# A change to a kernel

A Trainium2 kernel in raw Bass. Each change is traced through the code before it is run; then its result is given, and at the end why.

## The inputs

From the reference program:

~~~python
D_MODEL = 1024
BATCH = 1
SEQ = 512
DEPTH = 2
DEC_BATCH = 1
DEC_SEQ = 64
PAST_LEN = 256
CHUNK = 64
N_MIXERS = 2
N_LAYERS_A = (DEPTH + 1) // 2
N_LAYERS_B = DEPTH // 2
HEAD_DIM = 64
N_HEADS_A = 16
N_KV_A = 4
GQA_REP = N_HEADS_A // N_KV_A
N_IDX_HEADS = 8
IDX_DIM = 64
IDX_ROPE_DIM = 32
TOPK_CAP = 256
N_HEADS_B = 16
D_FF = -(-8 * D_MODEL // (3 * 256)) * 256
ROPE_THETA = 10000.0
QBLOCK = 128
EPS = 1e-6
FORGET_BIAS_MEAN = 3.0
A_WIDTHS = (N_HEADS_A * HEAD_DIM, N_KV_A * HEAD_DIM, N_KV_A * HEAD_DIM, N_IDX_HEADS * IDX_DIM, IDX_DIM, N_IDX_HEADS)
A_IN = sum(A_WIDTHS)
B_INNER = N_HEADS_B * HEAD_DIM
B_WIDTHS = (B_INNER, B_INNER, B_INNER, B_INNER, N_HEADS_B)
B_IN = sum(B_WIDTHS)
kernel_name = "dsa_fox_streaming_encoder_step"
_drawn_inputs = setup_inputs
def setup_inputs(seed: int = 0) -> dict:
    key = jax.random.key(seed)
    ks = jax.random.split(key, 24)
    def nrm(k, shape, s):
        return jax.random.normal(k, shape, jnp.float32) * s
    d = D_MODEL
    return {
        "x_prompt": nrm(ks[0], (BATCH, SEQ, d), 1.0),
        "x_sample": nrm(ks[1], (DEC_BATCH, DEC_SEQ, d), 1.0),
        "cache_a_k": nrm(ks[2], (N_LAYERS_A, DEC_BATCH, PAST_LEN, N_KV_A, HEAD_DIM), 1.0),
        "cache_a_v": nrm(ks[3], (N_LAYERS_A, DEC_BATCH, PAST_LEN, N_KV_A, HEAD_DIM), 1.0),
        "cache_a_kidx": nrm(ks[4], (N_LAYERS_A, DEC_BATCH, PAST_LEN, IDX_DIM), 1.0),
        "cache_b_k": nrm(ks[5], (N_LAYERS_B, DEC_BATCH, PAST_LEN, N_HEADS_B, HEAD_DIM), 1.0),
        "cache_b_v": nrm(ks[6], (N_LAYERS_B, DEC_BATCH, PAST_LEN, N_HEADS_B, HEAD_DIM), 1.0),
        "cache_b_logf": jax.nn.log_sigmoid(FORGET_BIAS_MEAN + nrm(ks[7], (N_LAYERS_B, DEC_BATCH, PAST_LEN, N_HEADS_B), 1.0)),
        "c_prompt": nrm(ks[8], (BATCH, d), 1.0),
        "c_sample": nrm(ks[9], (DEC_BATCH, d), 1.0),
        "w_ada": nrm(ks[10], (DEPTH, d, 6 * d), 0.5 * d ** -0.5),
        "b_ada": nrm(ks[11], (DEPTH, 6 * d), 0.01),
        "g_mix": 1.0 + nrm(ks[12], (DEPTH, d), 0.02),
        "g_ffn": 1.0 + nrm(ks[13], (DEPTH, d), 0.02),
        "w_in_a": nrm(ks[14], (N_LAYERS_A, d, A_IN), d ** -0.5),
        "w_out_a": nrm(ks[15], (N_LAYERS_A, N_HEADS_A * HEAD_DIM, d), (N_HEADS_A * HEAD_DIM) ** -0.5),
        "w_in_b": nrm(ks[16], (N_LAYERS_B, d, B_IN), d ** -0.5),
        "b_forget": FORGET_BIAS_MEAN + nrm(ks[17], (N_LAYERS_B, N_HEADS_B), 0.1),
        "w_out_b": nrm(ks[18], (N_LAYERS_B, B_INNER, d), B_INNER ** -0.5),
        "w_ffn_in": nrm(ks[19], (DEPTH, d, 2 * D_FF), d ** -0.5),
        "w_ffn_out": nrm(ks[20], (DEPTH, D_FF, d), D_FF ** -0.5),
        "w_ada_final": nrm(ks[21], (d, 2 * d), 0.5 * d ** -0.5),
        "b_ada_final": nrm(ks[22], (2 * d,), 0.01),
        "g_final": 1.0 + nrm(ks[23], (d,), 0.02),
    }
def setup_inputs(seed=0):
    import zlib
    import numpy as np
    out = dict(_drawn_inputs(seed))
    spreads = {}
    factors = {'cache_b_k': 4.822,
     'cache_b_v': 3.725,
     'cache_b_logf': 8.0,
     'b_ada': 3.345,
     'g_mix': 2.806,
     'g_ffn': 7.159,
     'b_ada_final': 4.275,
     'g_final': 3.028}
    for name, (base, spread) in spreads.items():
        noise = np.random.default_rng([zlib.crc32(name.encode()), seed]).standard_normal(out[name].shape)
        drawn = base * np.exp(spread * noise) if base else spread * noise
        out[name] = __import__('jax').numpy.asarray(drawn.astype(out[name].dtype))
    for name, factor in factors.items():
        out[name] = (out[name] * factor).astype(out[name].dtype)
    return out
~~~

## The kernel

This version passes the check below. Parts that the changes do not touch are left out, as marked.

~~~python
from contextlib import ExitStack
import numpy as np
import concourse.bass as bass
from concourse import mybir
from concourse.alu_op_type import AluOpType as ALU
F32 = mybir.dt.float32
F32R = mybir.dt.float32r
BF16 = mybir.dt.bfloat16
ACT = mybir.ActivationFunctionType
ds = bass.ds
P = 128
D = 1024
NP_, NS = 512, 64
TOK = NP_ + NS
HALF = TOK // 2
NB = 2 * P
PAST = 256
NK = NP_ + PAST + NS
HD = 64
KT = D // P
NQT = NP_ // P
PAIRS = 8
NG = 4
# ... lines 24 to 33 left out
OFF = [0, 128, 384, 768]
SOFF = 1280
U_KIW = 0
# ... lines 37 to 104 left out
K_HALF = (K_F0[0], K_F0[1], K_F1[0], K_F1[1])
ROW = (0, 1, 2, 5, 6, 7)
# ... lines 107 to 118 stand in the diff
T_LFO = T_B0 + 2
T_B = T_B0 + 5
ACT_N0, ACT_N1, ACT_N2, ACT_OB, ACT_N3 = 0, KT, 3 * KT, 5 * KT, 6 * KT
def norm_count(nz, h=0):
    return 2 * nz + h if nz else 1
# ... lines 124 to 132 stand in the diff
    pos = np.concatenate([np.arange(NP_), PAST + np.arange(NS)]).astype(np.float32)
    ident = np.eye(P, dtype=np.float32)
    tri = np.where(np.arange(P)[None, :] <= np.arange(P)[:, None], 0.0, NEG).astype(np.float32)
    out = [ident, tri]
# ... lines 137 to 151 left out
def encoder_step(nc, i, o):
    ctx = ExitStack()
    with ctx:
        def sem(name):
            return ctx.enter_context(nc.semaphore(name))
        def sb(name, shape, dt=F32, scope=ctx):
            return scope.enter_context(nc.sbuf_tensor(name, shape, dt))
# ... lines 159 to 167 left out
        ident, tri = consts[:, 0:P], consts[:, P:2 * P]
# ... lines 169 to 172 left out
        gains = sb("gains", [P, 40])
# ... lines 174 to 176 left out
        mods = sb("mods", [P, 112, 2])
        mulA = sb("mulA", [P, 5, KT, 2])
        bias_f = sb("bias_f", [16, 1])
        negmax = sb("negmax", [P, 4, 3])
        rowsum = sb("rowsum", [P, 4, 3])
        rinv = sb("rinv", [P, 4, 3])
        top8 = sb("top8", [P, 4, 8])
# ... lines 184 to 193 stand in the diff
        y_tok = sb("y_tok", [P, 10, 512], scope=s)
        sb("norm_pad", [P, 2 * HT * TOK + 2 * TOK - KT * TOK - 10 * 512], scope=s)
        sq = sb("sq", [P, 2, TOK], scope=s)
        ssq = sb("ssq", [P, TOK], scope=s)
        root = sb("root", [P, 6], scope=s)
# ... lines 199 to 237 left out
        kiT = sb("kiT", [P, NK], scope=a)
# ... lines 239 to 248 left out
        kc_in = sb("kc_in", [P, 2, NG, 2, HD], scope=b)
        kic_in = sb("kic_in", [P, 2, 2, HD], scope=b)
# ... lines 251 to 301 left out
        lin = ctx.enter_context(nc.psum_tensor("lin", [P, 2, 2, 512], F32))
        S = ctx.enter_context(nc.psum_tensor("S", [P, 2, 512], F32))
        T = ctx.enter_context(nc.psum_tensor("T", [P, 512], F32))
        O = ctx.enter_context(nc.psum_tensor("O", [P, 512], F32))
        y_bank = [T[:, :], O[:, :], lin[:, 0, 0, :], lin[:, 0, 1, :], lin[:, 1, 0, :], lin[:, 1, 1, :]]
        S2, T2, R = lin[:, 1, :, :], lin[:, 0, 0, :], lin[:, 0, 1, :]
        cum_dram = nc.dram_tensor("cum_dram", [16, NK], F32, kind="Internal").ap()
# ... lines 309 to 314 stand in the diff
        mm_done, mm_half, res_done = sem("mm_done"), sem("mm_half"), sem("res_done")
# ... lines 316 to 322 left out
        cs_zero, cs_done, ones_done = sem("cs_zero"), sem("cs_done"), sem("ones_done")
        t_ready, t_free = sem("t_ready"), sem("t_free")
        muls_step = sem("muls_step")
        sq_done, ssq_done, ss_done, root_done = sem("sq_done"), sem("ssq_done"), sem("ss_done"), sem("root_done")
# ... lines 327 to 396 left out
            return 16 * sum(len(perm_blocks(v)[0]) for v in units)
# ... lines 398 to 405 stand in the diff
            sp.dma_start(rows1[120:128, :], i["c_sample"].rearrange("b (r p) -> (b r) p", p=P)).then_inc(rows_in, 16)
# ... lines 407 to 413 stand in the diff
                    sp.wait_ge(act_ready, ACT_N0 + KT)
                sp.dma_start(ada_slot(n), ada_src(n // KT, n % KT)).then_inc(ada_in[n % 4], 16)
            def sum_load(k):
# ... lines 417 to 427 left out
                rows = slice(kt * P, (kt + 1) * P)
                src = i["w_ada"][1, rows, row * D:(row + 1) * D] if row < 6 else \
                    i["w_ada_final"][rows, (row - 6) * D:(row - 5) * D]
                sp.dma_start(sum_raw(k), src).then_inc(sum_in[k % 4], 16)
            def mid_load(r, kt, it=0, guard=None):
                if guard is not None:
                    sp.wait_ge(mid_acc, 4 * it + guard)
                sp.dma_start(ada_raw[:, r, :], i["w_ada"][1, ds(kt * P, P), MID:MID + 2 * D]).then_inc(mid_in[r], 16)
            def ada_src(b, kt):
                rows = slice(kt * P, (kt + 1) * P)
# ... lines 438 to 451 stand in the diff
                sp.dma_start(ada0_slot(kt), ada_src(0, kt)).then_inc(ada0_in[kt], 16)
# ... lines 453 to 468 left out
                w_load(U_QI + j, wa[:, 1536 + j * P:1536 + (j + 1) * P], KT, P)
# ... lines 470 to 476 stand in the diff
              .then_inc(const_in, 16)
            sp.dma_start(v4[:, 4:6, :], i["cache_a_v"][0, 0].rearrange("(t p) g d -> p t (g d)", p=P))\
# ... lines 479 to 484 stand in the diff
            rope_swap(U_QI)
# ... lines 486 to 618 left out
        def _(pe):
            def lin_part(u, part, kt, m, hi, lo, it=0, per=0, ready=None, some=None, at=None):
# ... lines 621 to 623 left out
                    steps = steps[a * kt // 4:b * kt // 4]
                if some is not None:
# ... lines 626 to 631 stand in the diff
                    if (p, t) == (1, 0):
                        pe.wait_ge(wlo_sem(u), per * it + lo_count(u))
# ... lines 634 to 637 left out
                    for h in range(2):
                        tok = slice(h * HALF, (h + 1) * HALF)
                        last = nc.tensor.matmul(lin_u(u)[0:m, tok], w, (lo if p == 2 else hi)[:, at(t) if at else t, tok],
# ... lines 641 to 643 left out
            def half_part(u, h, kt, m, hi, lo, steps, base=None, count=False):
                tok = half_tok(h)
# ... lines 646 to 697 left out
            def t_use(n, it=0, per=0):
                if n >= 1:
                    pe.wait_ge(t_free, per * it + n)
# ... lines 701 to 728 left out
            def sum_transpose(hb):
                pe.wait_ge(ada_row_done, 4 + hb)
                t_use(T_H[hb])
                for c in range(4):
                    last = nc.tensor.transpose(T[:, c * 64:(c + 1) * 64], ada_row[0:64, c * P:(c + 1) * P],
                                               ident[0:64, 0:64])
                last.then_inc(t_ready, 1)
            def ada_transpose(b, t):
                pe.wait_ge(ada_row_done, b + 1)
                t_use(t)
                for c in range(4):
# ... lines 740 to 783 stand in the diff
                last.then_inc(ss_done, 1)
            def norm_spread(nz, h=0):
                pe.wait_ge(rstd_done, norm_count(nz, h))
                for t in norm_tiles(nz, h):
                    out = S[:, 1, t * P:(t + 1) * P] if t < 4 else S[:, 0, P:2 * P]
# ... lines 789 to 801 stand in the diff
                    for t in (range(4) if e == 0 else (4,)):
                        w = P if t < 4 else NS
                        last = nc.tensor.transpose(T[0:w, (t % 4) * P:(t % 4 + 1) * P],
                                                   src[:, t * P:t * P + w], ident)
                    last.then_inc(t_ready, 1)
            def idx_unit(n):
# ... lines 808 to 814 left out
                rows, tok, keys, nk = ((P, qt * P, 0, (qt + 1) * P) if qt else (NS, NP_, NP_, PAST + NS))
# ... lines 816 to 821 left out
            def kiw_tokens():
                pe.wait_ge(rope_done, 1)
                t_use(T_KIW)
                for t in range(5):
                    w = P if t < 4 else NS
                    kcol = t * P if t < 4 else NP_ + PAST
                    nc.tensor.transpose(T[0:w, t * 72:t * 72 + 64], kiT[0:64, kcol:kcol + w], ident[0:64, 0:64])
                    last = nc.tensor.transpose(T[0:w, t * 72 + 64:t * 72 + 72], vTb[64:72, t * P:t * P + w],
                                               ident[64:72, 64:72])
# ... lines 831 to 833 left out
            for j, u in enumerate((U_QI + 2, U_QI + 3, U_K, U_K + 1)):
                for c in range(4):
                    lin_part(u, None, KT, P, act_hi, act_lo, some=LIN_STEPS[6 * c:6 * c + 6])
                    if j == 0 and c == 0:
                        kiw_tokens()
# ... lines 839 to 844 stand in the diff
            pe.wait_ge(rope_done, rope_of(U_K) + 1)
            token_major(kR, T_K0)
# ... lines 847 to 853 left out
            token_major(kR, T_K0 + 2)
# ... lines 855 to 904 left out
            def pv_unit(k, n, pair, t, it, per, tper, pT, pTs, vS, split, so_col=0):
                pe.wait_ge(t_free, tper * it + t + 1)
# ... lines 907 to 957 left out
            def pva_unit(n):
                k, pair = n % 4, n // 4
                pe.wait_ge(t_free, T_A + n + 1)
# ... lines 961 to 964 left out
                for e in range(2):
                    nc.tensor.matmul(R[64 * e:64 * e + 64, k * P:(k + 1) * P], rinv[:, k, e:e + 1].broadcast_to([P, 64]),
                                     ident, start=True, stop=True)
# ... lines 968 to 988 left out
            lin_part(U_Q + PAIRS - 1, 1, KT, P, act_hi, act_lo)
            lin_part(U_Q + PAIRS - 1, 2, KT, P, act_hi, act_lo)
            ada_transpose(2, T_ADA2)
            pe.wait_ge(lin_free[(U_OA - 1) % 2], free_count(U_OA - 1))
            pe.wait_ge(cache_in, 16 * 7)
            for n in range(4 * PAIRS):
                if n + 2 < 4 * PAIRS:
                    s_wait(n + 2)
                    sa_unit(n + 2)
# ... lines 998 to 1091 left out
            def k_tokens(half, par, kp, t, it=0, tper=0, per=0):
# ... lines 1093 to 1102 left out
                nc.tensor.transpose(T[0:NS, 0:P], kS_b[:, par, NP_ + PAST:NK], ident).then_inc(t_ready, 1)
# ... lines 1104 to 1185 left out
            norm_sums(4, 1)
# ... lines 1187 to 1192 left out
        def _(act):
            A = nc.scalar.activation
            def split_hi(u, n, it=0, per=0):
                act.wait_ge(raw_in[u % 2], 16 * ((per // 2) * it + u // 2 + 1))
# ... lines 1197 to 1216 stand in the diff
                for kt in range(KT):
                    act.wait_ge(y_done, kt + 1)
                    for c0, c1, st in ((0, NP_, 0), (NP_, TOK, 1)):
                        last = A(act_hi[:, kt, c0:c1], fo[:, kt, c0:c1], ACT.Identity, bias=mods[:, SHIFT[0] + kt, st:st + 1])
                    last.then_inc(acthi_done, 1)
            def square_half(nz, m, h):
                act.wait_ge(res_done, 4 * (nz - 1) + 2 * h + m - KT + 3)
                act.wait_ge(ssq_done, ssq_base(nz) + m)
                tok = half_tok(h)
                A(sq[:, m % 2, tok], x[:, m, tok], ACT.Square).then_inc(sq_done, 1)
            def root_half(nz, h):
                act.wait_ge(ss_done, norm_count(nz, h))
                cols = slice(0, 2) if h == 0 else slice(2, 5)
                A(root[:, cols], S[:, 0, cols], ACT.Sqrt, scale=1.0 / D, bias=eps[:, 0:1]).then_inc(root_done, 1)
# ... lines 1231 to 1236 left out
            def norm_halves(nz, u, cols):
                square_half(nz, KT - 2, 0)
                square_half(nz, KT - 1, 0)
                A(root[:, 5:6], eps[:, 0:1], ACT.Sqrt)
# ... lines 1241 to 1248 left out
            def ada_evac(b):
                act.wait_ge(ada_used, KT * (b + 1) if b < 3 else 3 * KT + b - 2)
# ... lines 1251 to 1260 stand in the diff
                r = rope_of(u)
# ... lines 1262 to 1264 left out
                rows = 64 if u == U_KIW else P
                last = A(rawb[0:rows, r % 2, :], lin_u(u)[0:rows, :], ACT.Copy)
# ... lines 1267 to 1269 left out
            def v_evac(u):
                act.wait_ge(mm_done, u + 1)
                if u == U_V:
                    act.wait_ge(t_ready, T_KIW + 1)
                else:
                    act.wait_ge(t_ready, T_V0 + 2)
# ... lines 1276 to 1284 left out
            def token_major_evac(dst, cols, t0):
                act.wait_ge(t_ready, t0 + 1)
                A(dst[:, 0:4, cols], T[:, :].rearrange("p (t c) -> p t c", t=4), ACT.Copy).then_inc(t_free, 1)
                row = 4 if dst is kout else 6
                act.wait_ge(t_ready, t0 + 2)
                A(dst[0:NS, row, cols], T[0:NS, 0:P], ACT.Copy).then_inc(t_free, 1)
            def idx_relu(n):
                qt = 3 - n % 4
                rows, nk = (P, (qt + 1) * P) if qt else (NS, PAST + NS)
# ... lines 1294 to 1296 left out
                A(rel[0:rows, n % 2, :, 0:nk], S[0:rows, :, 0:nk], ACT.Relu).then_inc(rel_done, 1)
# ... lines 1298 to 1303 left out
            A(kiT[64:P, NP_ + PAST:NK], kiT[0:64, NP_ + PAST:NK], ACT.Copy).then_inc(kidup_done, 1)
            for j in range(4):
# ... lines 1306 to 1308 left out
                if j == 0:
                    act.wait_ge(t_ready, T_KIW + 1)
# ... lines 1311 to 1314 left out
                    A(wi_t[0:NS, 4, :], Tk[0:NS, 4, 64:72], ACT.Copy, scale=(NIDX * HD) ** -0.5).then_inc(t_free, 1)
# ... lines 1316 to 1323 left out
            act.wait_ge(t_free, T_KIW + 1)
# ... lines 1325 to 1334 left out
            act.wait_ge(t_free, T_V0 + 4)
# ... lines 1336 to 1346 left out
            def exp_unit(k, n, it, per, pr, ps):
                act.wait_ge(max_done, per * it + n + 1)
                for e in range(2):
                    buf = probs(pr, k, e)
                    last = A(buf, buf, ACT.Exp, scale=-1.0, bias=negmax[:, k, e:e + 1],
                             accum_out=rowsum[:, k, e:e + 1])
                if k == 0:
                    last = A(ps[:, :], ps[:, :], ACT.Exp, scale=-1.0, bias=negmax[:, 0, 2:3],
                             accum_out=rowsum[:, 0, 2:3])
                last.then_inc(exp_done, 1)
            def pT_evac(k, t, n, it, per, tper, pT):
# ... lines 1358 to 1360 left out
                if k == 0:
                    A(pT[:, :, 0:P], T[:, 0:2 * P].rearrange("p (e c) -> p e c", e=2), ACT.Copy).then_inc(t_free, 1)
                else:
                    A(pT[:, 0, 0:(k + 1) * P], T[:, 0:(k + 1) * P], ACT.Copy).then_inc(t_free, 1)
# ... lines 1365 to 1391 left out
            def sum_evac(hb):
                act.wait_ge(ada_used, 3 * KT + hb + 1)
                act.wait_ge(t_ready, (T_H[hb - 1] if hb else T_ADA2) + 1)
# ... lines 1395 to 1509 left out
            A(eb[:, :], eb[:, :], ACT.Exp, scale=-1.0).then_inc(lf_act, 1)
# ... lines 1511 to 1519 left out
            def g_evac(par, u, it=0, per=0):
                act.wait_ge(mm_done, per * it + u + 1)
                A(gsig[:, par, :], lin_u(u), ACT.Exp, scale=-1.0).then_inc(lin_free[u % 2], 1)
            def k_tokens_evac(par, pair, t, sent, it=0, tper=0):
# ... lines 1524 to 1526 left out
                A(kout_b[:, 0:4, :], T[:, :].rearrange("p (t c) -> p t c", t=4), ACT.Copy).then_inc(t_free, 1)
                act.wait_ge(t_ready, tper * it + t + 2)
                A(kout_b[0:NS, 4, :], T[0:NS, 0:P], ACT.Copy)
                A(kS_b[:, par, NP_:NP_ + PAST], T[:, P:3 * P], ACT.Copy).then_inc(t_free, 1)
                act.wait_ge(t_free, tper * it + t + 2)
# ... lines 1532 to 1536 left out
            def v_tokens_evac(par, pair, t, it=0, tper=0):
                act.wait_ge(t_ready, tper * it + t + 1)
                A(vS_b[:, par, 0:3, :], T[:, 0:3 * P].rearrange("p (t c) -> p t c", t=3), ACT.Copy).then_inc(t_free, 1)
                act.wait_ge(t_ready, tper * it + t + 2)
                A(vS_b[:, par, 3, :], T[:, 0:P], ACT.Copy)
                A(vS_b[0:NS, par, 6, :], T[0:NS, P:2 * P], ACT.Copy).then_inc(t_free, 1)
                act.wait_ge(t_free, tper * it + t + 2)
# ... lines 1544 to 1561 left out
            A(lf_tok[0:NS, 4, :], T[0:NS, 64:80], ACT.Copy).then_inc(t_free, 1)
            act.wait_ge(t_free, T_LFO + 1)
# ... lines 1564 to 1622 left out
        def _(pool):
# ... lines 1624 to 1626 left out
                TT(w_lo[:, u % 2, 0:n], w_raw[:, u % 2, 0:n], w_hi[:, u % 2, 0:n].bitcast(F32), ALU.subtract)\
                    .then_inc(wlo_pool, 1)
# ... lines 1629 to 1650 stand in the diff
            def rope(u):
                r = rope_of(u)
# ... lines 1653 to 1658 left out
                TT(par, par, tables[:, 1, :], ALU.mult).then_inc(rope_step, 1)
                TT(raw, raw, tables[:, 0, :], ALU.mult).then_inc(rope_step, 1)
                steps[0] += 2
                pool.wait_ge(rope_step, steps[0])
                if u < U_V:
                    dst = kR[:, :]
                    if u == U_K + 1:
                        pool.wait_ge(kdup_done, 1)
                        pool.wait_ge(t_ready, T_K0 + 2)
                else:
                    dst = qo[:, u - U_Q, :]
                TT(dst, raw, par, ALU.add).then_inc(rope_done, 1)
# ... lines 1671 to 1761 left out
        def _(dve):
            V = nc.vector
            muls = [0]
# ... lines 1765 to 1767 left out
            V.tensor_copy(ident_b[:, :], ident)
            V.tensor_copy(tri_b[:, :], tri)
            dve.wait_ge(t_ready, 1)
            V.tensor_copy(vecs[:, :], T[:, 0:P]).then_inc(t_free, 1)
            dve.wait_ge(t_ready, 2)
# ... lines 1773 to 1788 stand in the diff
                                T[:, :].rearrange("p (c j s) -> p j c s", c=4, j=4)[:, :, :, 0:2],
                                vecs[:, 16 * b:16 * b + 16].rearrange("p (j c a) -> p j c a", j=4, a=1)
# ... lines 1791 to 1803 stand in the diff
                return V.scalar_tensor_tensor(fo[:, kt, c0:c1], x[:, kt, c0:c1], mulA[:, nz, kt, st:st + 1], r,
                                              ALU.mult, ALU.mult)
            def low_part(nz, kt, c0, c1, st):
                return V.scalar_tensor_tensor(act_lo[:, kt, c0:c1], fo[:, kt, c0:c1], mods[:, SHIFT[nz] + kt, st:st + 1],
                                              act_hi[:, kt, c0:c1].bitcast(F32), ALU.add, ALU.subtract)
            SAMPLE = (NP_, TOK, 1, S[:, 0, 2 * P - NS:2 * P])
            def norm0():
                dve.wait_ge(root_done, 1)
                V.reciprocal(rstd[:, :], root[:, 0:5]).then_inc(rstd_done, 1)
                ada_mods(0, T_ADA0)
                multiplier(0, T_ADA0)
                dve.wait_ge(rstd_spread, 1)
                parts = ((0, NP_, 0, S[:, 1, :]), SAMPLE)
# ... lines 1817 to 1825 left out
            def recip_half(nz, h):
                dve.wait_ge(root_done, norm_count(nz, h))
                cols = slice(0, 2) if h == 0 else slice(2, 5)
                V.reciprocal(rstd[:, cols], root[:, cols]).then_inc(rstd_done, 1)
            def half_parts(h):
                return ((0, NB, 0, S[:, 1, 0:NB]),) if h == 0 else ((NB, NP_, 0, S[:, 1, NB:NP_]), SAMPLE)
            def scale_half(nz, h):
                dve.wait_ge(rstd_spread, norm_count(nz, h))
# ... lines 1834 to 1837 left out
            def low_half(nz, act_base, h, first, end):
                for kt in range(first, end):
                    dve.wait_ge(acthi_done, act_base + KT * h + kt + 1)
                    for c0, c1, st, _ in half_parts(h):
# ... lines 1842 to 1847 stand in the diff
                    dve.wait_ge(const_in, 32)
                dve.wait_ge(perm_in[r % 2], perm_value(u))
                rows = 64 if u == U_KIW else P
                raw, par = rawb[0:rows, r % 2, :], permb[0:rows, r % 2, :]
                V.tensor_tensor(par, par, tables[0:rows, 3, :], ALU.mult).then_inc(ropev_step, 1)
                V.tensor_tensor(raw, raw, tables[0:rows, 2, :], ALU.mult).then_inc(ropev_step, 1)
                dve.wait_ge(ropev_step, 2 * r + 2)
                if u == U_KIW:
                    V.tensor_tensor(kiT[0:64, 0:NP_], raw[:, 0:NP_], par[:, 0:NP_], ALU.add)
                    V.tensor_tensor(kiT[0:64, NP_ + PAST:NK], raw[:, NP_:TOK], par[:, NP_:TOK], ALU.add)\
                        .then_inc(rope_done, 1)
                else:
                    V.tensor_tensor(qiT[:, u - U_QI, :], raw, par, ALU.add).then_inc(rope_done, 1)
            def score_sum(n):
                qt, j = 3 - n % 4, n // 4
                rows, tt, off, nk = (P, qt, OFF[qt], (qt + 1) * P) if qt else (NS, 4, SOFF, PAST + NS)
                dve.wait_ge(rel_done, n + 1)
                dst = sc[0:rows, off:off + nk]
                for e in range(2):
                    w = wi_t[0:rows, tt, 2 * j + e:2 * j + e + 1]
                    if j == 0 and e == 0:
                        V.tensor_scalar(dst, rel[0:rows, n % 2, 0, 0:nk], w, None, ALU.mult).then_inc(sc_step, 1)
                    else:
                        dve.wait_ge(sc_step, 2 * n + 1 if e else 2 * (n - 4) + 2)
                        V.scalar_tensor_tensor(dst, rel[0:rows, n % 2, e, 0:nk], w, dst, ALU.mult, ALU.add)\
                            .then_inc(sc_step, 1)
            for u in range(U_KIW, U_QI + 2):
                rope_idx(u)
# ... lines 1876 to 1881 stand in the diff
                    ada_mods(1, T_ADA1)
# ... lines 1883 to 1887 left out
            tiles = [(P, OFF[qt], (qt + 1) * P) for qt in (3, 2, 1)] + [(NS, SOFF, PAST + NS)]
            def top_round(use, base, it):
                m = len(use)
                for c, (rows, off, nk) in enumerate(use):
                    V.max(top8[0:rows, c, :], sc[0:rows, off:off + nk]).then_inc(top_step, 1)
# ... lines 1893 to 1904 left out
            V.tensor_scalar(sc[0:NS, SOFF:], sc[0:NS, SOFF:], TAKEN, NEG, ALU.not_equal, ALU.mult).then_inc(mask_done, 1)
# ... lines 1906 to 1933 left out
            def pT_evac(k, t, n, it, per, tper, pT, pTs):
# ... lines 1935 to 1937 left out
                if k == 0:
                    V.tensor_copy(pTs[:, 0:2, :], T[:, 0:2 * P].rearrange("p (b c) -> p b c", b=2))
                    V.tensor_copy(pTs[0:NS, 2, :], T[0:NS, 2 * P:3 * P]).then_inc(t_free, 1)
                else:
                    V.tensor_copy(pT[:, 1, 0:(k + 1) * P], T[:, 0:(k + 1) * P]).then_inc(t_free, 1)
# ... lines 1943 to 1961 left out
            def out_a(n):
# ... lines 1963 to 1970 left out
                if k == 3:
                    dve.wait_ge(o_copied, 2 * pair + 2)
                    V.tensor_tensor(qo[:, pair, 0:NP_], qo[:, pair, 0:NP_], R, ALU.mult).then_inc(o_free, 1)
            dve.wait_ge(kdup_done, 2)
            dve.wait_ge(t_ready, T_V0 + 4)
# ... lines 1976 to 2028 left out
            def half_sum(k):
# ... lines 2030 to 2034 left out
                for e in range(2):
                    if kt == 0:
                        V.tensor_scalar(acc[:, e, :], sum_raw(k), cs_w[:, 0, e:e + 1], None, ALU.mult).then_inc(ada_acc, 1)
                    else:
                        dve.wait_ge(ada_acc, 2 * k - 1 + e)
                        V.scalar_tensor_tensor(acc[:, e, :], sum_raw(k), cs_w[:, kt, e:e + 1], acc[:, e, :],
                                               ALU.mult, ALU.add).then_inc(ada_acc, 1)
            def mid_sum(r, e, pair, it):
# ... lines 2043 to 2045 left out
                V.scalar_tensor_tensor(acc_mid[:, e, :], ada_raw[:, r, :],
                                       cs_w[:, ds(pair, 1), e:e + 1].rearrange("p a c -> p (a c)"),
                                       acc_mid[:, e, :], ALU.mult, ALU.add).then_inc(mid_acc, 1)
            def sum_mods(hb):
                dve.wait_ge(t_ready, T_H[hb] + 1)
                m0 = 48 + 8 * hb
                V.tensor_tensor(mods[:, m0:m0 + 8, :].rearrange("p (j c) s -> p j c s", j=2),
                                T[:, 0:256].rearrange("p (c j s) -> p j c s", c=4, j=2)[:, :, :, 0:2],
                                vecs[:, m0:m0 + 8].rearrange("p (j c a) -> p j c a", j=2, a=1)
                                .broadcast_to([P, 2, 4, 2]), ALU.add).then_inc(t_free, 1)
# ... lines 2056 to 2077 left out
            def shift_steps(layer, nz):
                d, shift = dsh[:, layer, :, :], SHIFT[nz]
                V.tensor_tensor(d[:, :, 0:1], mods[:, shift:shift + 4, 1:2], mods[:, shift:shift + 4, 0:1], ALU.subtract)
                V.tensor_tensor(d[:, :, 1:3], mods[:, shift + 4:shift + 8, :], mods[:, shift:shift + 4, :], ALU.subtract)\
                    .then_inc(muls_step, 1)
                muls[0] += 1
                dve.wait_ge(muls_step, muls[0])
# ... lines 2085 to 2141 left out
            def combine(n, which):
# ... lines 2143 to 2159 left out
                V.tensor_tensor(out, in0, in1, ALU.add).then_inc(sv_step, 1)
            def gate_pair(n):
                dve.wait_ge(sg_done, 2 * n + 2)
                dve.wait_ge(sv_step, step(n, S_C21))
                V.tensor_tensor(hP, hP, Z[:, 2:4, :].rearrange("p a c -> p (a c)"), ALU.mult).then_inc(hf_done, 1)
# ... lines 2165 to 2197 left out
            def ffn_stage(layer, nz, gate, collect, sums, k0):
                u0, base, n0 = U_IN[layer], 2 * HT * layer, layer * N_ALL
                def full_gate(t, cut=HALF):
# ... lines 2201 to 2203 left out
                    V.tensor_tensor(hf[:, :], sg[:, :], lin_u(u + 1, cut), ALU.mult).then_inc(lin_free[(u + 1) % 2], 1)
# ... lines 2205 to 2209 left out
                def first_sums(n):
                    dve.wait_ge(t_free, T_ADA3 if n < N_A else T_H[(0, 5, 6)[half_of(n) - 1]] + 1)
# ... lines 2212 to 2259 left out
            V.tensor_copy(lfs[:, 0:PAST], T[0:16, 0:PAST]).then_inc(t_free, 1)
            chain(V.tensor_copy(lfs[:, PAST:], lb[:, NP_:TOK]))
            dve.wait_ge(t_free, T_LF + 1)
# ... lines 2263 to 2271 left out
            def gate(par, u, it=0, per=0):
                dve.wait_ge(lin_free[u % 2], (per // 2) * it + free_count(u))
                V.tensor_scalar(gsig[:, par, :], gsig[:, par, :], 1.0, None, ALU.add).then_inc(gsig_step, 1)
# ... lines 2275 to 2283 left out
            def b_body(it, last_turn):
                for r in range(2):
                    nxt = not (last_turn and r == 1)
                    for k in range(4):
# ... lines 2288 to 2300 left out
                        if k == 0:
# ... lines 2302 to 2304 left out
                            V.tensor_tensor(qo[:, ds(pair, 1), NP_:TOK].rearrange("p a c -> p (a c)"), T[:, 0:NS],
                                            gsig[:, r, NP_:TOK], ALU.mult).then_inc(t_free, 1)
# ... lines 2307 to 2309 left out
                        if k == 3:
                            dve.wait_ge(gsig_step, 12 * it + 6 * r + 6)
                            dve.wait_ge(pv_done, 8 * it + n + 1)
                            V.tensor_tensor(qo[:, ds(pair, 1), 0:NP_].rearrange("p a c -> p (a c)"), O[:, :],
                                            gsig[:, r, 0:NP_], ALU.mult).then_inc(o_free, 1)
# ... lines 2315 to 2356 left out
SCALE = [8, 32, 56, 80, 104]
GAIN = [0, 16, 8, 24, 32]
# ... lines 2359 to 2369 left out
def kernel(**inputs):
# ... lines 2371 to 2380 left out
    ins["consts"] = nc.dram_tensor("in_consts", consts.shape, F32, kind="ExternalInput").ap()
# ... lines 2382 to 2386 left out
~~~

## The check

Each version is built for the chip and then run in the instruction-level simulator with its race detector on. The run must end, and the outputs must be finite and agree with the reference within bounds. A version can fail by a data race, a semaphore race, a deadlock, NaN or inf, wrong values, a read of memory that it has not written, or a refusal by the build. The simulator fills memory that was never written with NaN and refuses most reads of bytes that still belong to an earlier tile.

## Change 1, to the kernel above

~~~diff
--- before.py
+++ after.py
@@ -107,12 +107,10 @@
 MID = 3 * D
 def last_sum(slot, end):
     return max(k for k in range(end) if k % 4 // 2 == slot)
-T_ROWS, T_X, T_KC, T_KIC, T_ADA0 = 0, 2, 12, 14, 15
-T_KIW = 16
-T_ADA1 = 17
-T_K0, T_V0 = 18, 22
-T_ADA2 = 26
-T_A = 27
+T_ROWS, T_ADA0, T_KIC, T_KIW, T_KC, T_ADA1 = 0, 2, 3, 4, 5, 7
+T_K0, T_V0 = 8, 12
+T_ADA2 = 16
+T_A = 17
 T_ADA3 = T_A + 4 * PAIRS
 T_LF = T_ADA3 + 3
 T_B0 = T_LF + 1
@@ -124,9 +122,9 @@
 def y_base(nz, h=0):
     return 2 * KT * nz - KT + KT * h if nz else 0
 def sq_base(nz):
-    return 10 * nz - 2 if nz else 0
+    return 10 * (nz - 1)
 def ssq_base(nz):
-    return 7 * nz + 1 if nz else 0
+    return 7 * (nz - 1)
 def rope_of(u):
     return u if u < U_V else u - 2
 def host_constants():
@@ -184,10 +182,12 @@
         eps = sb("eps", [P, 1])
         cell = sb("cell", [P, 17])
         dsh = sb("dsh", [P, 2, 4, 3])
+        ss_tok = sb("ss_tok", [P, 5])
         s = ExitStack()
         rows1 = sb("rows1", [P, P], scope=s)
         rows2 = sb("rows2", [40, P], scope=s)
         x_in = sb("x_in", [P, 5, D], scope=s)
+        x_sq = sb("x_sq", [P, 2, D], scope=s)
         s.close()
         s = ExitStack()
         fo = sb("fo", [P, KT, TOK], scope=s)
@@ -309,6 +309,8 @@
         const_in = sem("const_in")
         rows_in = sem("rows_in")
         x_loaded = [sem(f"x_loaded{t}") for t in range(5)]
+        xsq_done = sem("xsq_done")
+        xt_ready, xt_free = sem("xt_ready"), [sem("xt_free0"), sem("xt_free1")]
         cache_in = sem("cache_in")
         raw_in = [sem("raw_in0"), sem("raw_in1")]
         whi_done, wlo_pool, wlo_vec = sem("whi_done"), sem("wlo_pool"), sem("wlo_vec")
@@ -398,8 +400,6 @@
         @block.sync
         def _(sp):
             sp.dma_start(consts[:, :], i["consts"][:, 0:NCONST]).then_inc(const_in, 16)
-            for t in range(2):
-                sp.dma_start(x_in[:, t, :], i["x_prompt"][0, t * P:(t + 1) * P, :]).then_inc(x_loaded[t], 16)
             sp.dma_start(rows1[0:96, :], i["b_ada"].rearrange("l (r p) -> (l r) p", p=P)).then_inc(rows_in, 16)
             sp.dma_start(rows1[96:112, :], i["b_ada_final"].rearrange("(r p) -> r p", p=P)).then_inc(rows_in, 16)
             sp.dma_start(rows1[112:120, :], i["c_prompt"].rearrange("b (r p) -> (b r) p", p=P)).then_inc(rows_in, 16)
@@ -407,7 +407,6 @@
             sp.dma_start(rows2[0:16, :], i["g_mix"].rearrange("l (r p) -> (l r) p", p=P)).then_inc(rows_in, 16)
             sp.dma_start(rows2[16:32, :], i["g_ffn"].rearrange("l (r p) -> (l r) p", p=P)).then_inc(rows_in, 16)
             sp.dma_start(rows2[32:40, :], i["g_final"].rearrange("(r p) -> r p", p=P)).then_inc(rows_in, 16)
-            sp.dma_start(bias_f[:, :], i["b_forget"].rearrange("l n -> n l")).then_inc(rows_in, 16)
             def ada_load(n):
                 sp.wait_ge(ada_used, max(n - 3, min(n - 1, KT)))
                 if n == KT + 2:
@@ -438,14 +437,6 @@
                 if b == 6:
                     return i["w_ada_final"][rows, :]
                 return i["w_ada"][b // 3, rows, (b % 3) * 2048:(b % 3 + 1) * 2048]
-            for t in range(2, 4):
-                sp.dma_start(x_in[:, t, :], i["x_prompt"][0, t * P:(t + 1) * P, :]).then_inc(x_loaded[t], 16)
-            sp.dma_start(x_in[0:NS, 4, :], i["x_sample"][0, :, :]).then_inc(x_loaded[4], 16)
-            for dup in range(2):
-                sp.dma_start(kc_in[:, 0, :, dup, :], i["cache_a_k"][0, 0, 0:P]).then_inc(cache_in, 16)
-                sp.dma_start(kc_in[:, 1, :, dup, :], i["cache_a_k"][0, 0, P:2 * P]).then_inc(cache_in, 16)
-                sp.dma_start(kic_in[:, :, dup, :],
-                             i["cache_a_kidx"][0, 0].rearrange("(t p) d -> p t d", p=P)).then_inc(cache_in, 16)
             for kt in range(KT):
                 if kt >= 6:
                     sp.wait_ge(ada_used, kt - 5)
@@ -470,7 +461,9 @@
             def q_load(j):
                 w_load(U_Q + j, wa[:, j * P:(j + 1) * P], KT, P)
             qi_load(0)
-            sp.wait_ge(t_free, T_KIC + 1)
+            for dup in range(2):
+                sp.dma_start(kic_in[:, :, dup, :],
+                             i["cache_a_kidx"][0, 0].rearrange("(t p) d -> p t d", p=P)).then_inc(cache_in, 16)
             sp.wait_ge(rstd_spread, 1)
             sp.wait_ge(ada_used, KT)
             sp.dma_start(tables[:, :, :], i["consts"][:, NCONST:].rearrange("p (k t) -> p k t", k=4))\
@@ -479,6 +472,10 @@
               .then_inc(cache_in, 16)
             ada_load(8)
             qi_load(1)
+            for dup in range(2):
+                sp.dma_start(kc_in[:, 0, :, dup, :], i["cache_a_k"][0, 0, 0:P]).then_inc(cache_in, 16)
+                sp.dma_start(kc_in[:, 1, :, dup, :], i["cache_a_k"][0, 0, P:2 * P]).then_inc(cache_in, 16)
+            sp.dma_start(bias_f[:, :], i["b_forget"].rearrange("l n -> n l")).then_inc(rows_in, 16)
             ada_load(9)
             qi_load(2)
             rope_swap(U_KIW)
@@ -626,6 +623,9 @@
                     steps = some
                 if steps[0] == (0, 0):
                     pe.wait_ge(whi_done, per * it + u + 1)
+                    if u < 2:
+                        for h in range(2):
+                            pe.wait_ge(xt_free[h], 4 + (u == 0))
                     if u >= 2:
                         pe.wait_ge(lin_free[u % 2], (per // 2) * it + u // 2)
                 for p, t in steps:
@@ -740,44 +740,45 @@
                     last = nc.tensor.transpose(T[:, c * P:(c + 1) * P], ada_row[:, c * P:(c + 1) * P], ident)
                 last.then_inc(t_ready, 1)
             pe.wait_ge(const_in, 16)
-            pe.wait_ge(rows_in, 16 * 8)
+            pe.wait_ge(rows_in, 16 * 7)
             nc.tensor.transpose(T[:, 0:P], rows1[:, :], ident).then_inc(t_ready, 1)
             t_use(1)
             nc.tensor.transpose(T[:, 0:40], rows2[:, :], ident[0:40, 0:40]).then_inc(t_ready, 1)
             for t in range(5):
                 pe.wait_ge(x_loaded[t], 16)
-                w = P if t < 4 else NS
+                r = slice(0, P) if t < 4 else slice(P - NS, P)
                 for h in range(2):
-                    t_use(T_X + 2 * t + h)
+                    if t >= 2:
+                        pe.wait_ge(xt_free[h], t - 1)
                     for j in range(4):
                         c = (4 * h + j) * P
-                        last = nc.tensor.transpose(T[:, j * P:j * P + w], x_in[0:w, t, c:c + P], ident[0:w, 0:w])
-                    last.then_inc(t_ready, 1)
-            pe.wait_ge(cache_in, 16 * 6)
-            for h in range(2):
+                        last = nc.tensor.transpose(lin[:, t % 2, h, j * P:j * P + (P if t < 4 else NS)],
+                                                   x_in[r, t, c:c + P], ident[r, r])
+                    last.then_inc(xt_ready, 1)
+            def cache_index_keys():
+                pe.wait_ge(cache_in, 16 * 2)
+                t_use(T_KIC)
+                for t in range(2):
+                    last = nc.tensor.transpose(T[:, t * P:(t + 1) * P], kic_in[:, t, :, :], ident)
+                last.then_inc(t_ready, 1)
+            def cache_keys(h):
+                pe.wait_ge(cache_in, 16 * 7)
                 t_use(T_KC + h)
                 for g in range(2):
                     for t in range(2):
                         last = nc.tensor.transpose(T[:, (2 * g + t) * P:(2 * g + t + 1) * P],
                                                    kc_in[:, t, 2 * h + g, :, :], ident)
                 last.then_inc(t_ready, 1)
-            t_use(T_KIC)
-            for t in range(2):
-                last = nc.tensor.transpose(T[:, t * P:(t + 1) * P], kic_in[:, t, :, :], ident)
-            last.then_inc(t_ready, 1)
             def norm_tiles(nz, h):
                 return range(5) if nz == 0 else range(2) if h == 0 else range(2, 5)
             def norm_sums(nz, h=0):
-                if nz == 0:
+                if nz == 1 and h == 0:
                     pe.wait_ge(ones_done, 1)
-                    pe.wait_ge(ssq_done, KT)
-                    pe.wait_ge(sq_done, KT)
-                else:
-                    pe.wait_ge(ssq_done, ssq_base(nz) + 7)
-                    pe.wait_ge(sq_done, sq_base(nz) + 8 + 2 * h)
+                pe.wait_ge(ssq_done, ssq_base(nz) + 7)
+                pe.wait_ge(sq_done, sq_base(nz) + 8 + 2 * h)
                 for t in norm_tiles(nz, h):
                     tok = slice(t * P, (t + 1) * P) if t < 4 else slice(TOK - P, TOK)
-                    parts = [ssq[:, tok], sq[:, 1, tok]] if nz == 0 else [ssq[:, tok], sq[:, 0, tok], sq[:, 1, tok]]
+                    parts = [ssq[:, tok], sq[:, 0, tok], sq[:, 1, tok]]
                     for j, part in enumerate(parts):
                         last = nc.tensor.matmul(S[:, 0, t:t + 1], part, ones[:, 0:1], start=(j == 0),
                                                 stop=(j == len(parts) - 1))
@@ -789,13 +790,13 @@
                     last = nc.tensor.transpose(out, rstd[:, t:t + 1].broadcast_to([P, P]), ident)
                 last.then_inc(rstd_spread, 1)
             pe.wait_ge(cs_done, 1)
-            for kt in range(6):
+            for kt in range(3):
                 ada_step(kt)
-            norm_sums(0)
             norm_spread(0)
-            for kt in range(6, KT):
+            for kt in range(3, KT):
                 ada_step(kt)
             ada_transpose(0, T_ADA0)
+            cache_index_keys()
             def token_major(src, t0):
                 for e in range(2):
                     t_use(t0 + e)
@@ -839,6 +840,8 @@
                     idx_unit(4 * j + c)
                     if c < 3:
                         ada_step(KT + 3 * j + c)
+                    if j == 1 and c in (0, 2):
+                        cache_keys(c // 2)
                     if (j, c) == (3, 0):
                         ada_transpose(1, T_ADA1)
             lin_part(U_V, 0, KT, P, act_hi, act_lo)
@@ -1197,20 +1200,24 @@
                 if u >= 2:
                     act.wait_ge(mm_done, per * it + u - 1)
                 A(w_hi[:, u % 2, 0:n], w_raw[:, u % 2, 0:n], ACT.Copy).then_inc(whi_done, 1)
+            for t in range(5):
+                rows = slice(0, P) if t < 4 else slice(P - NS, P)
+                act.dma_start(x_in[rows, t, :], i["x_prompt"][0, t * P:(t + 1) * P, :] if t < 4 else i["x_sample"][0, :, :])\
+                    .then_inc(x_loaded[t], 16)
             act.wait_ge(cs_zero, 1)
             act.wait_ge(t_free, 1)
             A(cs_w[:, :, 0:2], vecs[:, 112:128].rearrange("p (s k) -> p k s", s=2), ACT.Silu).then_inc(cs_done, 1)
             def square(nz, m, it=0, per=0):
-                if m >= 2 or per:
+                if m >= 2:
                     act.wait_ge(ssq_done, per * it + ssq_base(nz) + m)
-                if nz >= 1 and m < 2:
+                else:
                     act.wait_ge(ss_done, norm_count(nz) - 1)
                 A(sq[:, m % 2, :], x[:, ds(per * it + m, 1), :].rearrange("p a c -> p (a c)"), ACT.Square)\
                     .then_inc(sq_done, 1)
             def norm0():
                 A(root[:, 5:6], eps[:, 0:1], ACT.Sqrt)
                 act.wait_ge(ss_done, 1)
-                A(root[:, 0:5], S[:, 0, 0:5], ACT.Sqrt, scale=1.0 / D, bias=eps[:, 0:1]).then_inc(root_done, 1)
+                A(root[:, 0:5], ss_tok[:, 0:5], ACT.Sqrt, scale=1.0 / D, bias=eps[:, 0:1]).then_inc(root_done, 1)
                 ada_evac(0)
                 split_hi(U_KIW, KT * 72)
                 split_hi(U_QI, N)
@@ -1251,10 +1258,18 @@
                 if b >= 1:
                     act.wait_ge(t_ready, T_ADA[b - 1] + 1)
                 A(ada_row[:, :], O[:, :], ACT.Copy).then_inc(ada_row_done, 1)
-            act.wait_ge(ones_done, 2)
-            act.wait_ge(t_free, T_KC)
-            for kt in range(KT):
-                square(0, kt)
+            act.wait_ge(ones_done, 3)
+            for t in range(5):
+                rows = slice(0, P) if t < 4 else slice(P - NS, P)
+                act.wait_ge(x_loaded[t], 16)
+                if t >= 2:
+                    act.wait_ge(xsq_done, t - 1)
+                last = A(x_sq[rows, t % 2, :], x_in[rows, t, :], ACT.Square, accum_out=ss_tok[rows, t:t + 1])
+                last.then_inc(ss_done if t == 4 else xsq_done, 1)
+                act.wait_ge(xt_ready, 2 * t + 2)
+                w = P if t < 4 else NS
+                A(x[:, 4:8, t * P:t * P + w], lin[:, t % 2, 1, :].rearrange("p (j c) -> p j c", j=4)[:, :, 0:w], ACT.Copy)\
+                    .then_inc(xt_free[1], 1)
             N = KT * P
             norm0()
             def raw_evac(u):
@@ -1629,22 +1644,19 @@
             nc.gpsimd.memset(cs_w[:, :, :], 0.0).then_inc(cs_zero, 1)
             nc.gpsimd.memset(ones[:, :], 1.0).then_inc(ones_done, 1)
             nc.gpsimd.memset(eps[:, :], EPS).then_inc(ones_done, 1)
+            nc.gpsimd.memset(ss_tok[:, :], 1.0).then_inc(ones_done, 1)
             nc.gpsimd.memset(pick[:, :, :], 0.0).then_inc(pick_done, 1)
             pool.wait_ge(pick_done, 1)
             for e in range(2):
                 last = nc.gpsimd.memset(pick[:, e, e:e + 1], 1.0)
             last.then_inc(pick_done, 1)
             def sum_start(nz):
-                if nz >= 1:
-                    pool.wait_ge(ss_done, norm_count(nz) - 1)
+                pool.wait_ge(ss_done, norm_count(nz) - 1)
                 nc.gpsimd.memset(ssq[:, :], 0.0).then_inc(ssq_done, 1)
             def sum_square(nz, m, it=0, per=0):
                 pool.wait_ge(sq_done, per * it + sq_base(nz) + m + 1)
                 pool.wait_ge(ssq_done, per * it + ssq_base(nz) + m + 1)
                 TT(ssq[:, :], ssq[:, :], sq[:, m % 2, :], ALU.add).then_inc(ssq_done, 1)
-            sum_start(0)
-            for kt in range(KT - 1):
-                sum_square(0, kt)
             pool.wait_ge(ada_used, 5)
             nc.gpsimd.memset(permb[:, :, :], 0.0).then_inc(perm_zero, 1)
             steps = [0]
@@ -1773,16 +1785,13 @@
             V.tensor_copy(gains[:, :], T[:, 0:40]).then_inc(t_free, 1)
             for t in range(5):
                 w = P if t < 4 else NS
-                for h in range(2):
-                    dve.wait_ge(t_ready, T_X + 2 * t + h + 1)
-                    V.tensor_copy(x[:, 4 * h:4 * h + 4, t * P:t * P + w],
-                                  T[:, :].rearrange("p (j c) -> p j c", j=4)[:, :, 0:w]).then_inc(t_free, 1)
-            for h in range(2):
+                dve.wait_ge(xt_ready, 2 * t + 1)
+                V.tensor_copy(x[:, 0:4, t * P:t * P + w],
+                              lin[:, t % 2, 0, :].rearrange("p (j c) -> p j c", j=4)[:, :, 0:w]).then_inc(xt_free[0], 1)
+            def cache_keys(h):
                 dve.wait_ge(t_ready, T_KC + h + 1)
                 V.tensor_copy(kT4[:, 2 * h:2 * h + 2, NP_:NP_ + PAST],
                               T[:, :].rearrange("p (g c) -> p g c", g=2)).then_inc(t_free, 1)
-            dve.wait_ge(t_ready, T_KIC + 1)
-            V.tensor_copy(kiT[:, NP_:NP_ + PAST], T[:, 0:PAST]).then_inc(t_free, 1)
             def ada_mods(b, t):
                 dve.wait_ge(t_ready, t + 1)
                 V.tensor_tensor(mods[:, 16 * b:16 * b + 16, :].rearrange("p (j c) s -> p j c s", j=4),
@@ -1791,13 +1800,9 @@
                                 .broadcast_to([P, 4, 4, 2]), ALU.add).then_inc(t_free, 1)
             def multiplier(nz, t):
                 dve.wait_ge(t_free, t + 1)
-                V.tensor_scalar(mulA[:, nz, :, :], mods[:, SCALE[nz]:SCALE[nz] + KT, :], 1.0, None, ALU.add)\
-                    .then_inc(muls_step, 1)
-                muls[0] += 1
-                dve.wait_ge(muls_step, muls[0])
-                V.tensor_tensor(mulA[:, nz, :, :], mulA[:, nz, :, :],
-                                gains[:, GAIN[nz]:GAIN[nz] + KT].rearrange("p (k a) -> p k a", a=1)
-                                .broadcast_to([P, KT, 2]), ALU.mult).then_inc(muls_step, 1)
+                V.scalar_tensor_tensor(mulA[:, nz, :, :], mods[:, SCALE[nz]:SCALE[nz] + KT, :], 1.0,
+                                       gains[:, GAIN[nz]:GAIN[nz] + KT].rearrange("p (k a) -> p k a", a=1)
+                                       .broadcast_to([P, KT, 2]), ALU.add, ALU.mult).then_inc(muls_step, 1)
                 muls[0] += 1
                 dve.wait_ge(muls_step, muls[0])
             def scale_part(nz, kt, c0, c1, st, r):
@@ -1842,6 +1847,8 @@
                         last = low_part(nz, kt, c0, c1, st)
                     last.then_inc(act_ready, 1)
             norm0()
+            dve.wait_ge(t_ready, T_KIC + 1)
+            V.tensor_copy(kiT[:, NP_:NP_ + PAST], T[:, 0:PAST]).then_inc(t_free, 1)
             def rope_idx(u):
                 r = rope_of(u)
                 if u == U_KIW:
@@ -1876,6 +1883,8 @@
             for j in range(4):
                 for c in range(4):
                     score_sum(4 * j + c)
+                    if j == 1 and c in (0, 2):
+                        cache_keys(c // 2)
                     if j in (1, 2) and c == 1:
                         rope_idx(U_QI + 1 + j)
                 if j == 2:
~~~

### Trace

1. The diff, in order.
 - T_* constants: x uses leave the T-bank count; order is now ROWS 0-1, ADA0 2, KIC 3, KIW 4, KC 5-6, ADA1 7, K0 8, V0 12, ADA2 16, A 17.
 - `sq_base`, `ssq_base` lose the norm 0 share (8 and 8).
 - New SBUF `ss_tok` [P,5] and `x_sq` [P,2,D], the latter in the closed scope s; new semaphores `xsq_done`, `xt_ready`, `xt_free[2]`.
 - sp: x, cache and bias_f loads move; the wait on T_KIC goes.
 - PE: x transposes go to `lin`; cache key transposes become functions; norm_sums(0) goes.
 - Act: issues x loads, squares in token layout with accum_out, evacuates half of x.
 - Pool: memset of ss_tok; norm 0 sums go.
 - DVE: evacuates the other half; cache_keys later; multiplier fused.

2. T counts. PE order: rows (0,1), ada_transpose(0) at use 2, cache_index_keys at 3, kiw_tokens at 4 (j 0, c 0), cache_keys(0) at j 1 c 0 = 5, cache_keys(1) at j 1 c 2 = 6, ada_transpose(1) at j 3 c 0 = 7, K0 8-11, V0 12-15, ADA2 16, A 17. The constants agree. The old ones were K0 18, V0 22, ADA2 26, A 27, the same spacing.
 Evacuations: use 2 DVE ada_mods, use 3 DVE kiT copy after norm0, use 4 act (`wi_t`), 5-6 DVE, 7 DVE. `act.wait_ge(t_free, T_KIW + 1)` means 5 and is met by act's own copy.

3. sq/ssq bases. Old sq_base(1) = 8, of which norm 0 gave 8; new 0. Old ssq_base(1) = 8: one memset plus seven sums; new 0. norm_sums(1) waits ssq 7 and sq 8 + 2h. Norm 1 posts one memset, then sums; the old wait of 15 also sat 7 above its base. The steps of 10 and 7 per norm are unchanged.
 The old norm 1 `square` with m < 2 waits `ss_done` norm_count(1) - 1 = 1, and act now posts that increment itself. For sum_start(1), ssq aliases scope s memory that x_in or other early tiles may hold. ss_done = 1 follows act's last square; ssq is next written in norm 1, far later.

4. ss_done increments: the old one came from PE norm_sums(0), value 1. Now `last.then_inc(ss_done if t == 4 else xsq_done, 1)` gives 1. xsq_done reaches 4, one from each of t 0..3. At t = 2 the wait is xsq_done 1, at t = 4 it is 3; x_sq slots alternate, so the slot is protected. On t = 4, slot 0 was last written at t = 2, which is xsq_done 3. Good. `act.wait_ge(ss_done, 1)` orders the root on the same engine behind t = 4's accumulation. xsq_done 3 was awaited at t = 4, which covers t 0..2. Is t = 3's accum_out (xsq_done 4) covered before root reads ss_tok[:, 3]?
 The ScalarE queue completes in order, and the semaphore fires at completion. ss_done = 1 comes from the later instruction on the same in-order queue, so t = 3 is complete too. The passing code uses this form with a group's last increment, for instance `last.then_inc(exp_done, 1)` after several accumulations.

5. ss_tok rows. For t = 4, rows 64..127 are written and rows 0..63 of column 4 hold 1.0 from the memset. Does norm_spread take the right ones? The old norm sums for t = 4 used `slice(TOK - P, TOK)`, so tokens 448..575 sit on partitions 0..127, and the sample ones on 64..127. The spread writes `S[:, 0, P:2 * P]`, and SAMPLE reads `S[:, 0, 2 * P - NS:2 * P]`, the last 64, partitions 64..127. This is why the sample load uses `slice(P - NS, P)`. The memset has ones_done 3; act waits for 3 before the squares. PE's `ones_done` wait of 1 now comes in norm 1. Is the ones memset the first increment on pool? Yes, as printed. The eps read in `A(root[:, 5:6], eps...)` is also behind 3.

6. x transposes. The tile is `lin[:, t % 2, h, ...]`, four banks. The input for t = 4 is x_in[64:128, 4, c:c+128] with ident[64:128, 64:128]; K = 64 at partition 64, output [128, 64]. The passing code has a like form, `ident[64:72, 64:72]`. Slot reuse: at t = 2, h, wait xt_free[h] >= 1 (t = 0 freed); at t = 4 the wait is 3. xt_free[h] is from one engine each, in order. Good.
 Banks: the DVE reads lin[:, t%2, 0], act reads lin[:, t%2, 1], PE writes others. At t, xt_ready = 2t+1 after h = 0 while PE writes bank h = 1 and DVE reads bank h = 0; distinct banks. Both are evacuated by one engine each.

7. Lin reuse by lin_part: what else uses `lin` before u = 0? Unit u uses lin_u(u), and T2/R only later. The wait for u = 0 is xt_free[h] >= 5, for u = 1 it is >= 4. u = 0 uses lin slot 0, last used by t = 4 (fifth free); u = 1 slot 1, last t = 3 (fourth). It sits in `steps[0] == (0, 0)`. Other lin users without that path, such as half_part, come later in program order.

8. Who orders readers of x? The DVE reads x in `scale_part` (norm 0): x[:, kt] for kt 4..7 was written by act, kt 0..3 by DVE itself. The DVE waits for root_done 1, which act posts after all its copies, in order: covered. For DVE's own copies of x, the last (t = 4) has many later DVE instructions and semaphore waits that depend on other work, but none on xt_free[0] itself. Is there a same-engine hazard the detector counts? The old code also read x after copies whose t_free increments DVE did not visibly await. Between them stand cache copies, formerly, and now the reciprocal, ada_mods and multiplier; `dve.wait_ge(t_free, t + 1)` waits on a later DVE instruction, whose completion implies the copy is complete on an in-order queue.
 Others reading x (residual, act squares) are behind act_ready or later chains.

9. Scope s aliasing. rows1, rows2, x_in, x_sq share bytes with the second scope: fo, y_tok. Sizes: rows 512 + 512, x_in 20480, x_sq 8192, end 29696 bytes. fo takes 8*576*4 = 18432, starting at rows1. fo's first writer is DVE norm0, after root_done 1: act has read all x_in and written x_sq. PE's transposes of x_in: act waited xt_ready 10 before its last copy, so complete. The bytes from 18432 to 29696 belong to the buffers after fo. The w/ada slots of early loads may live in other scopes (`kc_in`, `kic_in` in scope b). Does any DMA land in 21504..29696 early, for instance ada0_slot, w_raw? The slot definitions are left out. ada0 slots were placed so that x_in (end 21504) was avoided; x_sq adds 8192 bytes. If ada0_slot(kt) were y_tok-based, the loads could race with x_sq. The loads carry only `ada_used` waits, as `for kt in range(KT): if kt >= 6`, six slots of 8 KiB each; their places do not show. The space of norm scope already exceeds 29696: fo plus y_tok alone is 38912, so total growth is only ss_tok's.

10. The removed wait `sp.wait_ge(t_free, T_KIC + 1)` may have shielded kc_in/kic_in bytes, or others, from the tables load. Which buffer shares their bytes? The lines are left out. Previously these loads happened at the start, then later tiles overlapped them: tables were loaded behind the T_KIC wait, so tables, v4 or ada slots may lie over scope b. Now kic_in is loaded before tables, while PE reads kic_in only after ada_transpose(0), late. Does tables overlap kic_in? Tables' guards are now rstd_spread 1 and ada_used KT; neither follows cache_index_keys on PE. Tables under kic_in would then race, but the placement is unseen, so this is open. Scope b's later name `qiT` or `rel` would be written by rope_idx or act. DVE copies kiT from T at KIC before any rope_idx, so those writes follow PE's kic read. For kc_in, the PE read ends at j 1 c 2; writers such as sc, rel start at unit 0. That placement is equally unseen.

11. cache_in counts. kic 2 DMAs = 32, then v4 loads: `v4[:, 4:6]` gives a third, 48, and kc 4 gives 112. `cache_keys` waits 16*7, all of them. cache_index_keys waits 16*2 = 32: the kic pair is the first two, but the v4 load (third) and kc loads are issued later on the same queue. Can a third DMA's engine increments fill the count? sp waits between: rstd_spread 1, then `ada_used KT`, neither waits for kic's completion. The Trainium skill's DMA page says that with two DMAs in flight on one semaphore, a wait can pass before the earlier one landed. So wait >= 32 can be met by v4's partial increments: kic at 31 and v4 at 1 already give 32. v4's DMA is issued only after `ada_used` 8; PE reaches cache_index_keys after ada_step(7) and ada_transpose(0). PE's wait therefore really can be concurrent with v4's and kc's increments, with no wait by sp on cache_in >= 32 before v4.

12. Is an order hidden elsewhere? Before v4, the printed waits are rstd_spread, ada_used, none on cache_in. In the old code the first wait was 16*6 with v4 issued behind `t_free >= T_KIC + 1`, which followed PE's wait for 96; the removed line closed exactly this. Old rows_in of 8 included bias_f and nothing came after. New rows_in waits 16*7 with the eighth, bias_f, later: it is issued after rstd_spread, which follows PE's rows_in wait, so that one is ordered. The later cache_in waits of 16*7 take the full count. The left-out lines 479-484 may hold only the table of cache loads.

13. Remaining: multiplier fused, (scale + 1.0) * gain, in1 broadcast [P,8,2], legal in form; muls count consistent at one each. Act-issued DMAs are HWDGE, fine. x_loaded has one semaphore per tile.

14. Ranking. The wait `cache_in, 16 * 2` against a third increment from the v4 load, issued with no order after PE's wait, is a semaphore race on every schedule a detector considers. Aliasing of tables, kic_in and x_sq stays unseen. The forecast is a semaphore race at cache_in.

Verdict before the run: it fails with a semaphore race (chance of passing: 18 in 100).

### Result

The version failed with a semaphore race.

~~~text
SemaphoreRace: PE (I-884) waits for semaphore $111 cache_in >= 32, which can be met by SP (I-72) (incremented it to 16), SP (I-73) (incremented it to 32) and also by SP (I-73) (incremented it to 32), SP (I-77) (incremented it to 48): on hardware the wait may pass after either.
~~~

## Trying a fix

Steps 11 and 12 found it: PE (I-884) is `pe.wait_ge(cache_in, 16 * 2)`, SP's I-72 and I-73 are the `kic_in` loads (16, 32), and I-77 is the `v4` load (48). The repair can order I-77 after the 32. A wait on SP orders the `kc_in` loads too. The moved `bias_f` load likewise lost PE's `16 * 8` wait on `rows_in`; `cache_keys` can restore it.

~~~diff
--- before.py
+++ after.py
@@ -467,4 +467,5 @@
             sp.wait_ge(rstd_spread, 1)
             sp.wait_ge(ada_used, KT)
+            sp.wait_ge(cache_in, 16 * 2)
             sp.dma_start(tables[:, :, :], i["consts"][:, NCONST:].rearrange("p (k t) -> p k t", k=4))\
               .then_inc(const_in, 16)
@@ -764,4 +765,5 @@
             def cache_keys(h):
                 pe.wait_ge(cache_in, 16 * 7)
+                pe.wait_ge(rows_in, 16 * 8)
                 t_use(T_KC + h)
                 for g in range(2):
~~~

The third increment of `cache_in` is now ordered after both counted ones, so 32 has one meaning, and the total stays 7. Neither wait can block for good: the `kic_in` loads are issued before SP's wait, and `bias_f` follows the `kc_in` loads with no wait between. The main risk is a fault hidden so far: the removed `T_KIC` wait may also have guarded bytes whose placement is left out, or `x_sq` may overlap an early load. Chance of passing: 66 in 100.

The patched version passed the check.

The run confirms that SP's wait for 32 ends the race on `cache_in`, a real cure, though the patched version was not run on a chip. SP now holds `tables`, `v4` and its later loads until `kic_in` has landed, which gives up that overlap. The wait for `rows_in` is more order than the message asks for: the readers of `bias_f` are left out, so it is partly a guess, and no run tested it alone.

## Why change 1 failed

The Trainium skill's DMA page gives the rule: two DMAs in flight on one semaphore can satisfy a wait before the earlier one has landed. On a DMA semaphore, an increment outside the count is safe only when ordered after the wait or after the counted increments. The kernel before held the `v4` load behind `sp.wait_ge(t_free, T_KIC + 1)`. A chip could transpose stale `kic_in` bytes if one engine's share of those loads were still outstanding when the first increments of the `v4` load arrived (not run).

The trace in hindsight. The forecast was right; steps 11 and 12 decided it. Step 12 is false in "The left-out lines 479-484": they stand in the diff and hold v4's `.then_inc(cache_in, 16)`, `ada_load(8)`, `qi_load(1)`, `ada_load(9)`, `qi_load(2)` and `rope_swap(U_KIW)`; the change adds the four kc loads and the `bias_f` load after `qi_load(1)`. Step 8 is false where it says that the old code did not visibly await the `t_free` increments of the x copies: the old `multiplier(0, T_ADA0)` waited for `t_free` of 16, which counts them. Steps 9 and 10 rested on left-out buffer placements and partly guessed at them. The patched version keeps those placements and the order of the loads, and the checker finds no race over `x_sq`, `tables`, `kic_in` or `kc_in`. It orders `tables` after the landing of `kic_in`, but not after PE's read of it, so an overlap of the two would still be a race. It also keeps the x path through `lin`, the T counts and the norm bases of steps 2 to 8.

To carry over. When loads on a shared DMA semaphore are reordered or a wait on the issuing engine is removed, check for each wait below the semaphore's total whether a further increment can come both before that wait has passed and before the increments it counts have landed; an order after either one is enough.
